# A change to a kernel

A Trainium2 kernel in Tile. Each change is traced through the code before it is run; then its result is given, and at the end why.

## The inputs

From the reference program:

~~~python
D_MODEL = 1024
BATCH = 1
SEQ = 256
DEPTH = 1
DEC_BATCH = 1
DEC_SEQ = 1024
PAST_LEN = 128
MIX_WIDTH = D_MODEL
MLA_WIDTH = MIX_WIDTH // 2
NA_WIDTH = MIX_WIDTH - MLA_WIDTH
MLA_HEADS = 8
MLA_V_DIM = MLA_WIDTH // MLA_HEADS
MLA_NOPE_DIM = 64
MLA_ROPE_DIM = 32
MLA_QK_DIM = MLA_NOPE_DIM + MLA_ROPE_DIM
Q_LORA_RANK = 384
KV_LORA_RANK = 256
ROPE_THETA = 10000.0
Q_BLOCK = 128
NA_HEADS = 8
NA_HEAD_DIM = NA_WIDTH // NA_HEADS
GRID_W = 64
NA_KH = 8
NA_KW = 16
IN_COLS = Q_LORA_RANK + KV_LORA_RANK + MLA_ROPE_DIM + 3 * NA_WIDTH
D_FF = int(math.ceil(8 * D_MODEL / 3 / 256)) * 256
EPS = 1e-6
NEG_INF = -1e30
kernel_name = "hymba_mla_natten_encoder"
_drawn_inputs = setup_inputs
def setup_inputs(seed: int = 0) -> dict:
    key = jax.random.key(seed)
    ks = jax.random.split(key, 20)
    f32 = jnp.float32
    def w(k, shape, fan_in):
        return jax.random.normal(k, shape, f32) * (fan_in ** -0.5)
    def gain(k, shape):
        return 1.0 + 0.05 * jax.random.normal(k, shape, f32)
    L = DEPTH
    return {
        "x_prompt": jax.random.normal(ks[0], (BATCH, SEQ, D_MODEL), f32),
        "x_sample": jax.random.normal(ks[1], (DEC_BATCH, DEC_SEQ, D_MODEL), f32),
        "attn_norm_g": gain(ks[2], (L, D_MODEL)),
        "w_in": w(ks[3], (L, D_MODEL, IN_COLS), D_MODEL),
        "q_norm_g": gain(ks[4], (L, Q_LORA_RANK)),
        "kv_norm_g": gain(ks[5], (L, KV_LORA_RANK)),
        "w_uq": w(ks[6], (L, Q_LORA_RANK, MLA_HEADS * MLA_QK_DIM), Q_LORA_RANK),
        "w_ukv": w(ks[7], (L, KV_LORA_RANK, MLA_HEADS * (MLA_NOPE_DIM + MLA_V_DIM)), KV_LORA_RANK),
        "na_rpb": 0.1 * jax.random.normal(ks[8], (L, NA_HEADS, 2 * NA_KH - 1, 2 * NA_KW - 1), f32),
        "mla_out_g": gain(ks[9], (L, MLA_WIDTH)),
        "na_out_g": gain(ks[10], (L, NA_WIDTH)),
        "w_o": w(ks[11], (L, MIX_WIDTH, D_MODEL), MIX_WIDTH),
        "ffn_norm_g": gain(ks[12], (L, D_MODEL)),
        "w_gate": w(ks[13], (L, D_MODEL, D_FF), D_MODEL),
        "w_up": w(ks[14], (L, D_MODEL, D_FF), D_MODEL),
        "w_down": w(ks[15], (L, D_FF, D_MODEL), D_FF),
        "final_norm_g": gain(ks[16], (D_MODEL,)),
    }
def setup_inputs(seed=0):
    import zlib
    import numpy as np
    out = dict(_drawn_inputs(seed))
    spreads = {}
    factors = {}
    for name, (base, spread) in spreads.items():
        noise = np.random.default_rng([zlib.crc32(name.encode()), seed]).standard_normal(out[name].shape)
        drawn = base * np.exp(spread * noise) if base else spread * noise
        out[name] = __import__('jax').numpy.asarray(drawn.astype(out[name].dtype))
    for name, factor in factors.items():
        out[name] = (out[name] * factor).astype(out[name].dtype)
    return out
~~~

## The kernel

This version passes the check below. Parts that the changes do not touch are left out, as marked.

~~~python
import math
from contextlib import ExitStack
import numpy as np
import concourse.bass as bass
import concourse.tile as tile
from concourse import mybir
from concourse.masks import make_identity
from concourse._compat import with_exitstack
F32 = mybir.dt.float32
F32R = mybir.dt.float32r
AF = mybir.ActivationFunctionType
ALU = mybir.AluOpType
AX = mybir.AxisListType
PSUM = bass.MemoryType.PSUM
P = 128
D = 1024
NTOK_P, NTOK_S = 256, 1024
NTOK = NTOK_P + NTOK_S
NT = NTOK // P
KC = D // P
QR, KVR, RD = 384, 256, 32
CW = QR + KVR + RD
HEADS = 8
PAIRS = HEADS // 2
DH = 64
DFF = 2816
NF = DFF // P
EPS = 1e-6
NEG = -1e30
QSCALE = 96 ** -0.5
NSCALE = 0.125
CHUNKS = ((0, 256), (256, 512), (768, 512))
@with_exitstack
def encoder_trunk(ctx: ExitStack, tc: tile.TileContext, x_tm, x_T, g_attn, w_c, w_v, w_qk,
                  g_q, g_kv, w_qn, w_qr, w_k, w_uv, rpb_s, rpb_p, g_mix, w_o, g_ffn,
                  w_gate, w_up, w_down, g_fin, cos_k, sin_k, m_int, m_edge,
                  m_prompt, y):
# ... lines 38 to 43 left out
    act_d = {m: [tc.dram_tile([P, NTOK // 2], F32, name=f"act{m}_d{f}") for f in range(NF // 2)]
             for m in range(1, 8)}
    xm_d = [tc.dram_tile([P, D], F32, name=f"xm_d{t}") for t in range(NT)]
    def pool(name, bufs=1, side=None, space=None):
        kw = {"reuse_waits": "tile"}
        if side:
            kw["side"] = side
        if space:
            kw["space"] = space
        return tc.alloc_tile_pool(name=name, bufs=bufs, **kw)
    def load(out, in_):
        nc.sync.dma_start(out=out, in_=in_)
    def store(out, in_):
        nc.scalar.dma_start(out=out, in_=in_)
    def store_p(out, in_):
        nc.gpsimd.dma_start(out=out, in_=in_)
    def store_r(out, in_):
        nc.scalar.dma_start(out=out.bitcast(F32), in_=in_.bitcast(F32))
    def load_r(out, in_):
        nc.sync.dma_start(out=out.bitcast(F32), in_=in_.bitcast(F32))
    const = pool("const")
    ctx.enter_context(tc.manual_schedule(engines={mybir.EngineType.SP}))
    ident = const.tile([P, P], F32, name="ident")
    make_identity(nc, ident)
    ones = const.tile([P, P], F32, name="ones")
    nc.vector.memset(ones, 1.0)
    mhalf = const.tile([P, 2], F32, name="mhalf")
    nc.vector.memset(mhalf, -0.5)
    def rstd_of(out, ss, n):
        w = out.shape[1]
        nc.gpsimd.tensor_scalar(out=out, in0=ss, scalar1=1.0 / n, scalar2=EPS,
                                op0=ALU.mult, op1=ALU.add)
        nc.gpsimd.tensor_tensor(out=out, in0=out, in1=mhalf[:, 0:w], op=ALU.pow)
    def split_w(hi, lo, raw):
        nc.gpsimd.tensor_scalar(out=hi, in0=raw, scalar1=1.0, scalar2=1.0, op0=ALU.mult,
                                op1=ALU.mult)
        nc.gpsimd.tensor_tensor(out=lo, in0=raw, in1=hi, op=ALU.subtract)
    def split_ps(hi, lo, ps):
        i = nc.scalar.copy(out=hi, in_=ps)
        nc.vector.tensor_sub(out=lo, in0=ps, in1=hi)
        return i.ins
    def split_ps_scaled(hi, lo, ps, s):
        nc.scalar.activation(hi, ps, AF.Copy, scale=s)
        nc.vector.scalar_tensor_tensor(out=lo, in0=ps, scalar=s, in1=hi,
                                       op0=ALU.mult, op1=ALU.subtract)
    def mm3(out, sh, sl, mh, ml, first, last, onto=False):
        kw = {"skip_group_check": True} if onto else {}
        nc.tensor.matmul(out, lhsT=sh, rhs=mh, start=first, stop=False, **kw)
        nc.tensor.matmul(out, lhsT=sh, rhs=ml, start=False, stop=False, **kw)
        return nc.tensor.matmul(out, lhsT=sl, rhs=mh, start=False, stop=last, **kw).ins
    p1 = pool("p1")
    hT_h = p1.tile([P, KC, NTOK], F32R, name="hT_h")
    hT_l = p1.tile([P, KC, NTOK], F32R, name="hT_l")
# ... lines 97 to 101 left out
    ga = p1.tile([P, KC], F32, name="ga")
    gq_b = ra.tile([P, QR + KVR], F32, name="gq_b")
    ck = ra.tile([P, NT, RD], F32, name="ck")
    sk = ra.tile([P, NT, RD], F32, name="sk")
    wr = ra.tile([P, 2, 3, 256], F32R, name="wr")
    wc, step = [], {}
    HOLD = {(0, 768): (7, 2), (1, 0): (8, 2), (1, 256): (9, 0), (1, 768): (9, 1)}
    NU = 3
    def split_g(h, l, raw, kc):
        nc.scalar.activation(h, raw, AF.Copy, scale=ga[:, kc:kc + 1])
        nc.vector.scalar_tensor_tensor(out=l, in0=raw, scalar=ga[:, kc:kc + 1], in1=h,
                                       op0=ALU.mult, op1=ALU.subtract)
    def load_wc(kc):
        nm = ("wqk_raw", "wqk_h", "wqk_l", "wqk_h", "wqk_l")
        raw = (rb.tile([P, KC, P], F32, name=nm[kc], bufs=1 if kc == 0 else 2)
               .rearrange("p a b -> p (a b)")[:, 0:CW] if kc < 5 else
               rx.tile([P, CW], F32, name="wc_raw", bufs=2))
        load(raw, w_c[kc])
        h = ra.tile([P, CW], F32R, name=f"wc_h{kc}")
        l = ra.tile([P, CW], F32R, name=f"wc_l{kc}")
        split_g(h, l, raw, kc)
        wc.append((h, l))
    def split_x(t, xT, q=None):
        ks = slice(0, KC) if q is None else slice(4 * q, 4 * q + 4)
        sl = (slice(None), ks, slice(t * P, (t + 1) * P))
        nc.scalar.copy(out=hT_h[sl], in_=xT[:, ks])
        nc.vector.tensor_sub(out=hT_l[sl], in0=xT[:, ks], in1=hT_h[sl])
    def load_half(t, xT, q):
        load(xT[:, 4 * q:4 * q + 4], x_T[t, :, 4 * q:4 * q + 4])
    def rms_x(t):
        x = rx.tile([P, D], F32, name="x", bufs=2)
        load(x, x_tm[t * P:(t + 1) * P, :])
        ss = ra.tile([P, 1], F32, name="ssx", bufs=2)
        nc.scalar.activation(x, x, AF.Square, accum_out=ss)
        r = ra.tile([P, 1], F32, name="rx", bufs=4)
        rstd_of(r, ss, D)
        return r
    def scale_x(t, xT, r):
        rm = ra.tile([P, P], F32, name="r_m", bufs=1)
        nc.gpsimd.tensor_scalar(out=rm, in0=ones, scalar1=r, scalar2=1.0, op0=ALU.mult,
                                op1=ALU.mult)
        rr = px.tile([P, P], F32, name="rr", bufs=2)
        nc.tensor.matmul(rr, lhsT=rm, rhs=ident, start=True, stop=True)
        nc.vector.tensor_mul(out=xT, in0=xT, in1=rr.unsqueeze(1).to_broadcast([P, KC, P]))
        split_x(t, xT)
    def norm_tile(t):
        xT = (rb.tile([P, KC, P], F32, name="wqk_h", bufs=2) if t in (3, 4) else
              rx.tile([P, KC, P], F32, name="xT", bufs=3))
        load(xT, x_T[t])
        scale_x(t, xT, rms_x(t))
    def latents(t, r0=None):
        ts_ = slice(t * P, (t + 1) * P)
        pq = pa.tile([P, QR], F32, name="lat", bufs=4)
        pk = pa.tile([P, QR], F32, name="lat", bufs=4)[:, 0:KVR + RD]
        for kc in range(KC):
            wh, wl = wc[kc]
            f, e = kc == 0, kc == KC - 1
            mm3(pq, hT_h[:, kc, ts_], hT_l[:, kc, ts_], wh[:, 0:QR], wl[:, 0:QR], f, e)
            mm3(pk, hT_h[:, kc, ts_], hT_l[:, kc, ts_], wh[:, QR:], wl[:, QR:], f, e)
        ss = ra.tile([P, 2], F32, name="ssc", bufs=2)
        r = ra.tile([P, 2], F32, name="rc", bufs=2)
        c = ra.tile([P, CW], F32, name="c", bufs=2)
        junk = ra.tile([P, QR], F32, name="junk")
        kr = c[:, QR + KVR:]
        t2 = ra.tile([P, RD], F32, name="kr_t", bufs=2)
# ... lines 167 to 169 left out
        else:
            nc.scalar.activation(c[:, 0:QR], pq, AF.Copy, scale=r0)
            nc.vector.tensor_scalar(out=c[:, QR:], in0=pk, scalar1=r0, scalar2=1.0,
                                    op0=ALU.mult, op1=ALU.mult)
        nc.gpsimd.tensor_tensor(out=t2[:, 0:16], in0=kr[:, 16:32], in1=sk[:, t, 0:16], op=ALU.mult)
        nc.gpsimd.tensor_tensor(out=t2[:, 16:32], in0=kr[:, 0:16], in1=sk[:, t, 16:32], op=ALU.mult)
        nc.gpsimd.tensor_tensor(out=kr, in0=kr, in1=ck[:, t], op=ALU.mult)
        nc.scalar.activation(junk, c[:, 0:QR], AF.Square, accum_out=ss[:, 0:1])
        nc.scalar.activation(junk[:, 0:KVR], c[:, QR:QR + KVR], AF.Square, accum_out=ss[:, 1:2])
        nc.gpsimd.tensor_scalar(out=r[:, 0:1], in0=ss[:, 0:1], scalar1=1.0 / QR, scalar2=EPS,
                                op0=ALU.mult, op1=ALU.add)
        nc.gpsimd.tensor_scalar(out=r[:, 1:2], in0=ss[:, 1:2], scalar1=1.0 / KVR, scalar2=EPS,
                                op0=ALU.mult, op1=ALU.add)
        nc.gpsimd.tensor_tensor(out=r, in0=r, in1=mhalf, op=ALU.pow)
        nc.vector.scalar_tensor_tensor(out=c[:, 0:QR], in0=c[:, 0:QR], scalar=r[:, 0:1],
                                       in1=gq_b[:, 0:QR], op0=ALU.mult, op1=ALU.mult)
        nc.vector.scalar_tensor_tensor(out=c[:, QR:QR + KVR], in0=c[:, QR:QR + KVR],
                                       scalar=r[:, 1:2], in1=gq_b[:, QR:],
                                       op0=ALU.mult, op1=ALU.mult)
        nc.gpsimd.tensor_tensor(out=kr, in0=kr, in1=t2, op=ALU.add)
        stg = ra.tile([P, 2, 6, P], F32R, name="stg", bufs=2)
        tq = pa.tile([P, 4, P], F32, name="trc")
# ... lines 192 to 194 left out
        tk = pa.tile([P, 4, P], F32, name="trc")
# ... lines 196 to 199 left out
        for s in range(2):
            store_r(cT_d[s, :, :, ts_].rearrange("c p t -> p c t"), stg[:, s, 0:5])
            store_r(kr_d[s, :, ts_], stg[0:RD, s, 5])
        return stg
    def load_wr():
        for c in range(3):
            raw = rx.tile([P, CW], F32, name="wc_raw", bufs=2)[:, 0:256]
            load(raw, w_qr[:, c])
            split_w(wr[:, 0, c], wr[:, 1, c], raw)
    def rope_q(t, stg):
        ts_ = slice(t * P, (t + 1) * P)
        bank = pa.tile([P, 512], F32, name="pr")
        pr = bank[:, 0:256]
# ... lines 213 to 215 left out
        t1 = ra.tile([P, HEADS, RD], F32, name="qr1", bufs=2)
        t2 = ra.tile([P, HEADS, RD], F32, name="qr2", bufs=2)
# ... lines 218 to 222 left out
        nc.vector.tensor_mul(out=t2[:, :, 16:32], in0=pv[:, :, 0:16],
                             in1=sb[:, :, 16:32].to_broadcast([P, HEADS, 16]))
        nc.gpsimd.tensor_tensor(out=t1, in0=t1, in1=t2, op=ALU.add)
        tr = bank[:, 256:].rearrange("p (g t) -> p g t", g=2)
        for g in range(2):
            step[t, 2] = nc.tensor.transpose(tr[:, g], t1[:, 4 * g:4 * g + 4].rearrange("p h d -> p (h d)"), ident).ins
        sr = ra.tile([P, 2, 2, P], F32R, name="sr", bufs=2)
        split_ps_scaled(sr[:, 0], sr[:, 1], tr, QSCALE)
        for s in range(2):
            store_r(rope_d[:, s, :, ts_].rearrange("g p t -> p g t"), sr[:, s])
    xu = [rx.tile([P, KC, P], F32, name="xT", bufs=3) for _ in range(NU)]
    load_half(0, xu[0], 0)
# ... lines 235 to 237 left out
    for kc in range(KC):
# ... lines 239 to 249 left out
    load_wr()
    for t in range(NT):
        if NU < t + 3 < NT:
            norm_tile(t + 3)
        stg = latents(t, ru[t] if t < NU else None)
        if t < NU:
            scale_x(t, xu[t], ru[t])
        if t + 3 == NT:
            rx.release()
            px.release()
# ... lines 260 to 264 left out
    def qk_weights(i):
        raw = rb.tile([P, KC, P], F32, name="wqk_raw")
        load(raw, w_qk[i])
        wh = rb.tile([P, KC, P], F32R, name="wqk_h", bufs=2)
        wl = rb.tile([P, KC, P], F32R, name="wqk_l", bufs=2)
        nc.gpsimd.tensor_tensor(out=raw, in0=raw, op=ALU.mult,
                                in1=ga.unsqueeze(2).to_broadcast([P, KC, P]))
        split_w(wh, wl, raw)
        wqk[i] = wh, wl
    def qk_ftile(i):
        wh, wl = wqk[i]
        dst = rq if (i // 2) % 2 == 0 else rc
        nm = "qk"[i % 2]
        ab = [dst.tile([P, NTOK], F32R, name=f"{nm}{x}") for x in "ab"]
        kl = dst.tile([P, NTOK], F32R, name="kl") if nm == "k" else None
        for c0, cn in CHUNKS:
            o = pj.tile([P, 512], F32, name="pj", bufs=2)[:, 0:cn]
# ... lines 282 to 288 left out
            for u in range(2):
                own, oth = slice(64 * u, 64 * u + 64), slice(64 - 64 * u, 128 - 64 * u)
                if nm == "q":
                    nc.scalar.activation(ab[u][own, sl], o[own], AF.Copy, scale=NSCALE)
                    nc.vector.scalar_tensor_tensor(out=ab[u][oth, sl], in0=o[own], scalar=NSCALE,
                                                   in1=ab[u][own, sl], op0=ALU.mult,
                                                   op1=ALU.subtract)
                else:
# ... lines 297 to 306 left out
    V = rV.tile([P, NT, 512], F32, name="V")
    rv = pool("rv", side="right")
    wv = []
    for kc in range(KC):
        raw = rv.tile([P, 512], F32, name="wv_raw", bufs=6)
        load(raw, w_v[kc])
        h = rv.tile([P, 512], F32R, name=f"wv_h{kc}")
        l = rv.tile([P, 512], F32R, name=f"wv_l{kc}")
        split_g(h, l, raw, kc)
        wv.append((h, l))
    for t in range(NT):
        ts_ = slice(t * P, (t + 1) * P)
        pv = pb.tile([P, 512], F32, name="na_t", bufs=2)
        for kc in range(KC):
            mm3(pv, hT_h[:, kc, ts_], hT_l[:, kc, ts_], wv[kc][0], wv[kc][1],
                kc == 0, kc == KC - 1)
        nc.scalar.copy(out=V[:, t], in_=pv)
# ... lines 324 to 328 left out
    mi_s = rcm.tile([P, 2, 384], F32, name="mi_s")
    mp_s = rcm.tile([P, 2, 256], F32, name="mp_s")
    load(mi_s[:, 0], m_int)
    load(mi_s[:, 1], m_edge)
    qz = [[rcm.tile([P, P], F32R, name=f"qz{hh}{n}") for n in range(2)] for hh in range(2)]
    for hh in range(2):
        for z in qz[hh]:
            nc.gpsimd.memset(z[64 - 64 * hh:128 - 64 * hh].bitcast(F32), 0.0)
    load(mp_s, m_prompt)
    def na_bias(p):
        g = rcm.tile([P, 16, 2, 24], F32, name="g_s")
# ... lines 340 to 344 left out
        if p < PAIRS - 1:
            bs = rc.tile([P, 2, 2, 384], F32, name="b_s")
            bs = [bs[:, hh] for hh in range(2)]
            bp = rc.tile([P, 2, 2, 256], F32, name="b_p")
        else:
            bs = [rb.tile([P, KC, P], F32, name="wqk_h", bufs=2).rearrange("p a b -> p (a b)")
                  [:, 0:768].rearrange("p (e n) -> p e n", e=2) for _ in range(2)]
            bp = rb.tile([P, 2, 2, 256], F32, name="wqk_raw")
        for hh in range(2):
            gv = g[:, :, hh, :].rearrange("p r (g j) -> p g r j", j=8)
            for e in range(2):
                for gg in range(3):
                    nc.gpsimd.tensor_tensor(
                        out=bs[hh][:, e, gg * P:(gg + 1) * P].rearrange("p (r j) -> p r j", j=8),
                        in0=gv[:, gg],
                        in1=mi_s[:, e, gg * P:(gg + 1) * P].rearrange("p (r j) -> p r j", j=8),
                        op=ALU.add)
        gp = rcm.tile([P, 2, 4, 2, 64], F32, name="g_p")
        lp = PAIRS * 7 * 254
        for T in range(2):
# ... lines 365 to 368 left out
            for hh in range(2):
                for u in range(2):
                    us = slice(u * P, (u + 1) * P)
                    nc.gpsimd.tensor_tensor(
                        out=bp[:, T, hh, us].rearrange("p (r c) -> p r c", r=4),
                        in0=gp[:, T, :, hh, 32 * u:32 * u + 32],
                        in1=mp_s[:, T, us].rearrange("p (r c) -> p r c", r=4), op=ALU.add)
        return bs, bp
    def na_pair(p, bs, bp):
        (qa, qb, _), (ka, kb, kl) = qk[2 * p], qk[2 * p + 1]
        units = [("s", j) for j in range(8)] + [("p", j) for j in range(2)]
        for n_unit, (kind, j) in enumerate(units):
# ... lines 381 to 389 left out
            l = rc.tile([P, 2], F32, name="na_l", bufs=3)
            nm = rc.tile([P, 2], F32, name="na_m", bufs=3)
            o = pb.tile([P, 2, DH], F32, name="na_o", bufs=2)
            for hh in range(2):
                hs = slice(64 * hh, 64 * hh + 64)
                s = pb.tile([P, 384], F32, name="na_s", bufs=2)[:, 0:n]
                qs, ks = slice(qt * P, qt * P + P), slice(k0, k0 + n)
                q, k = (qa, ka) if hh == 0 else (qb, kb)
                z = qz[hh][n_unit % 2]
                nc.gpsimd.tensor_copy(out=z[hs], in_=q[hs, qs])
                nc.tensor.matmul(s, lhsT=q[:, qs], rhs=k[:, ks], start=True, stop=False)
                nc.tensor.matmul(s, lhsT=z, rhs=kl[:, ks], start=False, stop=True)
# ... lines 402 to 409 left out
                sb = rc.tile([P, 384], F32, name="na_sb", bufs=4)[:, 0:n]
                nc.vector.tensor_tensor_reduce(out=sb, in0=s, in1=bias, scale=-1.0, scalar=3e38,
                                               op0=ALU.add, op1=ALU.min,
                                               accum_out=nm[:, hh:hh + 1])
                nc.scalar.activation(sb, sb, AF.Exp, scale=-1.0, bias=nm[:, hh:hh + 1],
                                     accum_out=l[:, hh:hh + 1])
                tp = pb.tile([P, 384], F32, name="na_t", bufs=2)[:, 0:n]
                for i in range(len(kts)):
                    nc.tensor.transpose(tp[:, i * P:(i + 1) * P], sb[:, i * P:(i + 1) * P], ident)
                pt = rc.tile([P, 384], F32, name="na_pt", bufs=3)[:, 0:n]
# ... lines 420 to 423 left out
                h = 2 * p + hh
                for i, kt in enumerate(kts):
                    nc.tensor.matmul(o[:, hh], lhsT=pt[:, i * P:(i + 1) * P],
                                     rhs=V[:, kt, h * DH:(h + 1) * DH],
                                     start=i == 0, stop=i == len(kts) - 1)
            r = rc.tile([P, 2], F32, name="na_r", bufs=3)
            nc.vector.reciprocal(r, l)
            bt = rc.tile([P, 2, DH], F32, name="na_b", bufs=4)
# ... lines 432 to 448 left out
    lstack, rslot = [], {}
    for nm in ("lc", "lw", "ke", "kp", "qp", "p2", "qA", "lv0"):
        rslot[nm] = pool(nm)
        lstack.append(rslot[nm])
    for nm in ("qC", "rp", "lv1", "ko", "qB"):
        rslot[nm] = pool(nm, side="right")
        lstack.append(rslot[nm])
    lc, lw, p2, rp = (rslot[nm] for nm in ("lc", "lw", "p2", "rp"))
    k_slot = [[rslot["k" + x].tile([P, 2, 1024], F32R, name=f"mk{i}{x}") for i in range(2)]
              for x in "eo"]
    q_slot = [[rslot["q" + x].tile([P, 2, 512], F32R, name=f"mq{i}{x}") for i in range(2)]
              for x in "ABC"]
    qp_slot = [rslot["qp"].tile([P, 2, 256], F32R, name=f"mqp{i}") for i in range(2)]
    kp_slot = [rslot["kp"].tile([P, 2, 256], F32R, name=f"mkp{i}") for i in range(2)]
# ... lines 463 to 466 left out
    def s_tile(which=None):
        i = s_count[0] % 2 if which is None else which
        s_count[0] = i + 1
        return (ppa, ppb)[i].tile([P, 1024], F32, name=f"S{i}")
    def small_w(src, n):
        raw = lw.tile([P, 512], F32, name="w2_raw", bufs=2)
        rv_ = raw[:, 0:n * P].rearrange("p (a b) -> p a b", b=P)
        load(rv_, src)
        w = lw.tile([P, 2, 3, P], F32R, name="w2", bufs=3)
        split_w(w[:, 0, 0:n], w[:, 1, 0:n], rv_)
        return w
    cT = [[None] * 5 for _ in range(2)]
    def load_cT(a, b, s):
        x = lc.tile([P, b - a, NTOK], F32R, name=f"cT{s}{a}")
        load_r(x, cT_d[s, a:b].rearrange("c p t -> p c t"))
        for c in range(a, b):
            cT[s][c] = x[:, c - a]
    vt, wv2 = {}, []
    def make_V():
        for t in list(range(2, NT)) + [0, 1]:
            ts_ = slice(t * P, (t + 1) * P)
            pv = pp.tile([P, 512], F32, name="o", bufs=2)
            for c in range(2):
                mm3(pv, cT[0][3 + c][:, ts_], cT[1][3 + c][:, ts_], wv2[c][:, 0], wv2[c][:, 1],
                    c == 0, c == 1)
            v = rslot[f"lv{t % 2}"].tile([P, HEADS, 2, DH], F32R, name=f"v{t}")
# ... lines 493 to 497 left out
    def zero_spare(x, i):
        rows = x[96:128] if i == 0 else x[0:32]
        for s in range(2):
            for a in range(0, x.shape[-1], min(512, x.shape[-1])):
                nc.gpsimd.memset(rows[:, s, a:a + min(512, x.shape[-1])].bitcast(F32), 0.0)
    def q_tile(p, i, ch):
        x = qp_slot[i] if ch == 0 else q_slot[(2 * p + ch - 1) % 3][i]
        r0, hrow = 64 - 32 * i, 32 * ((2 * p + i) % 4)
        a, n = CHUNKS[ch]
        load_r(x[r0:r0 + 32],
               rope_d[p // 2, :, hrow:hrow + 32, a:a + n].rearrange("s p t -> p s t"))
        return x
    def k_tile(p, i, ch):
        x = kp_slot[i] if ch == 0 else k_slot[p % 2][i]
        r0 = 64 - 32 * i
        a, n = ((0, 256), (256, 1024))[ch]
        if p < 2 and (ch == 1 or p == 0):
            load_r(x[r0:r0 + 32], kr_d[:, :, a:a + n].rearrange("s p t -> p s t"))
            zero_spare(x, i)
        return x
    def put_q(x, i, ps):
        rs = slice(64 * i, 64 * i + 64)
        split_ps_scaled(x[rs, 0], x[rs, 1], ps[rs], QSCALE)
    def passes(outs, w, c0, nk):
        for k in range(nk):
            for n, (i, m) in enumerate(((0, 0), (0, 1), (1, 0))):
                for o, a, w_ in outs:
                    nc.tensor.matmul(o, lhsT=w[:, i, k], rhs=cT[m][c0 + k][:, a:a + w_],
                                     start=k == 0 and n == 0, stop=k == nk - 1 and n == 2)
    def project_first():
# ... lines 528 to 531 left out
        K = [[k_tile(0, i, ch) for ch in range(2)] for i in range(2)]
        for s in range(2):
            load_cT(0, 3, s)
        for c in range(2):
            raw = lw.tile([P, 512], F32, name="w2_raw", bufs=2)
            load(raw, w_uv[c])
            wt = q_slot[2][c]
            split_w(wt[:, 0], wt[:, 1], raw)
            wv2.append(wt)
        Q = [[q_tile(0, i, ch) for ch in range(2)] for i in range(2)]
        for i in range(2):
# ... lines 543 to 560 left out
        return Q, K, wq
    cur = project_first()
    def project(w, c0, nk, parts=(0, 1, 2)):
        pS = s_tile()
        pP = pp.tile([P, 512], F32, name="o", bufs=2)[:, 0:256] if 0 in parts else None
        outs = [(pP, 0, 256), (pS[:, 0:512], 256, 512), (pS[:, 512:], 768, 512)]
        passes([outs[i] for i in parts], w, c0, nk)
        return pP, pS
    def project_pair(p):
        wq = small_w(w_qn[p], 3)
        wk = small_w(w_k[p], 2)
        K = [[k_tile(p, i, ch) for ch in range(2)] for i in range(2)]
        Q = [[q_tile(p, i, ch) for ch in range(2)] for i in range(2)]
# ... lines 574 to 584 left out
    def project_rest(p, Q, wq):
        for i in range(2):
            Q[i].append(q_tile(p, i, 2))
        _, pS = project(wq, 0, 3, (2,))
        for i in range(2):
            put_q(Q[i][2], i, pS[:, 512:])
    def attend(p, Q, K, c_lo, c_hi, sample, between=None):
# ... lines 592 to 597 left out
        for c in range(c_lo, c_hi):
            at = p2.tile([P, 2, P], F32, name="at", bufs=2)
            for i in range(2):
# ... lines 601 to 603 left out
                l = p2.tile([P, 2], F32, name="ml", bufs=3)
                nm = p2.tile([P, 2], F32, name="mm", bufs=3)
                if sample:
                    pt = [[rp.tile([P, 4, 256], F32R, name="PT", bufs=6) for _ in range(ngrp)]
                          for _ in range(2)]
                else:
                    both = rp.tile([P, 2, 2, 256], F32R, name="PT", bufs=6)
                    pt = [[both[:, 0]], [both[:, 1]]]
                for u in range(2):
                    us = slice(u * P, (u + 1) * P)
                    qs = slice(q0 + u * P, q0 + (u + 1) * P)
                    S = s_tile()[:, 0:ntok]
                    for a in range(0, ntok, step):
                        mm3(S[:, a:a + step], q[:, 0, qs], q[:, 1, qs],
                            k[:, 0, a:a + step], k[:, 1, a:a + step], True, True)
                    nc.vector.reduce_max(out=nm[:, u:u + 1], in_=S, axis=AX.X, negate=True)
                    ex = p2.tile([P, 1024], F32, name="ex", bufs=2)[:, 0:ntok]
                    nc.scalar.activation(ex, S, AF.Exp, bias=nm[:, u:u + 1], scale=1.0,
                                         accum_out=l[:, u:u + 1])
                    for g in range(ngrp):
                        tp = pp.tile([P, 4, P], F32, name="tp", bufs=2)[:, 0:gk]
# ... lines 625 to 631 left out
                oT = pp.tile([P, 512], F32, name="o", bufs=2)[:, 0:256]
# ... lines 633 to 639 left out
                os_ = p2.tile([P, 256], F32, name="os", bufs=2)
                last_os[0] = nc.scalar.copy(out=os_, in_=oT).ins
                op = pp.tile([P, 512], F32, name="o", bufs=2)[:, 0:256]
# ... lines 643 to 645 left out
                ob = p2.tile([P, 2, 2, DH], F32, name="ob", bufs=2)
                nc.scalar.copy(out=ob.rearrange("p u s d -> p (u s d)"), in_=op)
                r = p2.tile([P, 2], F32, name="mr", bufs=3)
                nc.vector.reciprocal(r, l)
                nc.gpsimd.tensor_tensor(out=ob[:, :, 0], in0=ob[:, :, 0], in1=ob[:, :, 1],
                                        op=ALU.add)
                nc.gpsimd.tensor_tensor(out=at[:, :, i * DH:(i + 1) * DH], in0=ob[:, :, 0],
                                        in1=r.unsqueeze(2).to_broadcast([P, 2, DH]),
                                        op=ALU.mult)
            row = base + c * 256
            store(a_d[row:row + 256, p * P:(p + 1) * P].rearrange("(u t) f -> t u f", u=2), at)
    for p in range(PAIRS):
        attend(p, cur[0], cur[1], 0, 1, True, make_V if p == 0 else None)
        if p == 0:
            project_rest(0, cur[0], cur[2])
        attend(p, cur[0], cur[1], 0, 1, False)
        nxt = project_pair(p + 1) if p + 1 < PAIRS else None
        attend(p, cur[0], cur[1], 1, 2, True)
        if nxt:
            project_rest(p + 1, nxt[0], nxt[2])
        attend(p, cur[0], cur[1], 2, 4, True)
        cur = nxt
    for x in reversed(lstack):
        x.release()
    ppb.release()
    pp.release()
    ppa.release()
    NQ = NTOK // 2
    NS = NQ // 2
    rS = pool("rS", side="right")
    rY = pool("rY", side="right")
    rA = pool("rA", side="right")
    rB = pool("rB", side="right")
    S = {}
    for m in (1, 2):
        x = rS.tile([P, 2, 4, NQ], F32R, name=f"S{m}")
        S[m] = [x[:, 0], x[:, 1]]
    R = {b: (rA if b[0] == "1" else rB).tile([P, 4, NQ], F32, name="zA" if b[0] == "1" else "zB",
                                             bufs=2) for b in ("11", "12", "21", "22")}
    rw, rt0, rm, rt1, rxm = r3 = [pool(nm) for nm in ("r3w", "r3t0", "r3m", "r3t1", "r3x")]
    po = pool("po", space=PSUM, side="right")
    gm = rm.tile([P, KC], F32, name="gm")
    gf = rm.tile([P, KC], F32, name="gf")
    load(gm, g_mix)
    load(gf, g_ffn)
    wo = []
    for kc in range(KC):
        raw = rm.tile([P, D], F32, name="m", bufs=3)
        load(raw, w_o[kc])
        wt = rw.tile([P, 2, D], F32R, name=f"wo{kc}")
        nc.gpsimd.tensor_scalar(out=raw, in0=raw, scalar1=gm[:, kc:kc + 1], scalar2=1.0,
                                op0=ALU.mult, op1=ALU.mult)
        split_w(wt[:, 0], wt[:, 1], raw)
        wo.append(wt)
    def mix_in(t):
        ts_ = slice(t * P, (t + 1) * P)
        mx = rm.tile([P, D], F32, name="m", bufs=3)
        load(mx[:, 0:512], a_d[ts_, :])
        load(mx[:, 512:], b_d[ts_, :])
        x = rxm.tile([P, D], F32, name="x", bufs=2)
        load(x, x_tm[ts_, :])
        mn = rm.tile([P, D], F32, name="m", bufs=3)
        ss = rm.tile([P, 2], F32, name="ssm", bufs=2)
        r = rm.tile([P, 2], F32, name="rm", bufs=2)
        for i in range(2):
            hs = slice(i * 512, (i + 1) * 512)
            nc.scalar.activation(mn[:, hs], mx[:, hs], AF.Square, accum_out=ss[:, i:i + 1])
        rstd_of(r, ss, 512)
        for i in range(2):
            hs = slice(i * 512, (i + 1) * 512)
            nc.gpsimd.tensor_scalar(out=mn[:, hs], in0=mx[:, hs], scalar1=r[:, i:i + 1],
                                    scalar2=1.0, op0=ALU.mult, op1=ALU.mult)
        mT = (rt1 if t % 2 else rt0).tile([P, 2, KC, P], F32R, name=f"mT{t % 2}")
        for q in range(2):
            tr = po.tile([P, 4, P], F32, name="trm", bufs=1)
            for i in range(4):
                kc = 4 * q + i
                nc.tensor.transpose(tr[:, i], mn[:, kc * P:(kc + 1) * P], ident)
            last_split[0] = split_ps(mT[:, 0, 4 * q:4 * q + 4], mT[:, 1, 4 * q:4 * q + 4], tr)
        return mT, x
    def out_proj(t, mT, x):
        for hf in range(2):
            hs = slice(hf * 512, (hf + 1) * 512)
            ps = po.tile([P, 512], F32, name="po", bufs=2)
            for kc in range(KC):
                last = mm3(ps, mT[:, 0, kc], mT[:, 1, kc], wo[kc][:, 0, hs], wo[kc][:, 1, hs],
                           kc == 0, kc == KC - 1)
            nc.vector.tensor_add(out=x[:, hs], in0=ps, in1=x[:, hs])
        return last
    def ffn_in(t, x):
        h2 = rm.tile([P, D], F32, name="m", bufs=3)
        ss = rm.tile([P, 1], F32, name="ssh", bufs=2)
        r = rm.tile([P, 1], F32, name="rh", bufs=2)
        nc.scalar.activation(h2, x, AF.Square, accum_out=ss)
        store(xm_d[t], x)
        rstd_of(r, ss, D)
        nc.vector.tensor_scalar(out=h2, in0=x, scalar1=r, scalar2=1.0, op0=ALU.mult,
                                op1=ALU.mult)
        c0 = (t % 5) * P
        cs = slice(c0, c0 + P)
        tr = []
        for q in range(2):
            tr.append(po.tile([P, 4, P], F32, name="trm" if t >= NT - 2 and q else "trh", bufs=1))
            for i in range(4):
                kc = 4 * q + i
                nc.tensor.transpose(tr[q][:, i], h2[:, kc * P:(kc + 1) * P], ident)
            o = R[f"{q + 1}{t // 5 + 1}"]
            if q == 0:
                nc.vector.tensor_mul(out=o[:, :, cs], in0=tr[q],
                                     in1=gf[:, 0:4].unsqueeze(2).to_broadcast([P, 4, P]))
            else:
                for i in range(4):
                    nc.scalar.activation(o[:, i, cs], tr[q][:, i], AF.Copy,
                                         scale=gf[:, 4 + i:5 + i])
        if t < 5:
            split_S(1, cs)
            split_S(2, cs)
            return
        nm = ("A21", "A22", "sum", "sum", "A12")[t - 5]
        T2[t - 5] = rY.tile([P, 4, P], F32, name=nm, bufs=2 if nm == "sum" else 1)
        eng = nc.vector if t == NT - 1 else nc.gpsimd
        difference(eng, R["11"][:, :, cs], R["12"][:, :, cs], R["11"][:, :, cs])
        difference(eng, T2[t - 5], R["22"][:, :, cs], R["11"][:, :, cs])
        if t < NT - 2:
            differences(eng, t)
    def difference(eng, out, a, b):
        eng.tensor_tensor(out=out, in0=a, in1=b, op=ALU.subtract)
    def differences(eng, t):
        cs = slice((t % 5) * P, (t % 5 + 1) * P)
        difference(eng, R["12"][:, :, cs], R["22"][:, :, cs], R["12"][:, :, cs])
        difference(eng, R["21"][:, :, cs], R["21"][:, :, cs], T2[t - 5])
    SRC = {1: R["11"], 2: R["21"], 7: R["12"], 4: R["21"], 5: R["11"], 3: R["22"]}
    T2 = {}
    def split_S(m, cs, src=None):
        src = SRC[m][:, :, cs] if src is None else src
        i0 = nc.scalar.copy(out=S[m][0][:, :, cs], in_=src)
        i1 = nc.vector.tensor_sub(out=S[m][1][:, :, cs], in0=src, in1=S[m][0][:, :, cs])
        return i0.ins, i1.ins
    def split_A(raw):
        hi = rY.tile([P, 4, P], F32R, name="wc", bufs=6)
        lo = rY.tile([P, 4, P], F32R, name="wc", bufs=6)
        i0 = nc.scalar.copy(out=hi, in_=raw)
        i1 = nc.gpsimd.tensor_tensor(out=lo, in0=raw, in1=hi, op=ALU.subtract)
        return hi, lo, i0.ins, i1.ins
    def load_A(i, fp, b, out=None):
        if out is None:
            out = rY.tile([P, 4, P], F32, name=f"A{b}", bufs=2 if b == "11" else 1)
        load(out, src[i][fp, int(b[0]) - 1, int(b[1]) - 1])
        return out
    def sum_A(out, a, b, op=ALU.subtract):
        nc.gpsimd.tensor_tensor(out=out, in0=a, in1=b, op=op)
    def operand(A, m, s2=None, s4=None):
        if m == 6:
            A["s1"] = rY.tile([P, 4, P], F32, name="sum", bufs=2)
            A["s2"] = rY.tile([P, 4, P], F32, name="sum", bufs=2) if s2 is None else s2
            sum_A(A["s1"], A["21"], A["22"], ALU.add)
            sum_A(A["s2"], A["s1"], A["11"])
            w = split_A(A["s2"])
            if s4:
                A["s4"] = rY.tile([P, 4, P], F32, name=s4)
            else:
                A["s4"] = A["s2"]
            sum_A(A["s4"], A["12"], A["s2"])
            return w
        if m == 7:
            sum_A(A["21"], A["11"], A["21"])
        return split_A(A[{1: "11", 2: "12", 7: "21", 4: "22", 5: "s1", 3: "s4"}[m]])
    src = (w_gate, w_up)
    pm = [pool("pm0", space=PSUM)]
    cur = mix_in(0)
    A0, w0 = ({}, {}), {}
    for t in range(NT):
        with tc.issue_after(last_split[0]):
            nxt = mix_in(t + 1) if t + 1 < NT else None
        if t == 6:
            for m, i, b in ((1, 0, "11"), (2, 0, "12"), (1, 1, "11")):
                A0[i][b] = load_A(i, 0, b)
                w0[m, i] = operand(A0[i], m)
        if t == 7:
            A0[1]["12"] = load_A(1, 0, "12")
        last_mm = out_proj(t, *cur)
        ffn_in(t, cur[1])
        cur = nxt
    for x in reversed(r3):
        x.release()
    po.release()
    pm.append(pool("pm1", space=PSUM, side="right"))
    SEQ = (1, 2, 6, 7, 4, 5, 3)
    CHAIN = {2: 1, 4: 7, 3: 5}
    M_OUT = {1: ((0, 1), None), 2: ((0, 0), None), 6: ((0, 1), (0, 1)), 7: ((1, 1), (0, 1)),
             4: ((1, 0), (0, 1)), 5: ((1, 1), (1, 1)), 3: ((0, 1), (0, 1))}
    DONE = {2: (0, 0), 4: (1, 0), 5: (1, 1), 3: (0, 1)}
    l4 = [pool("l4a"), pool("l4z"), pool("l4b")]
    def product(C, w, m, s, held, bank=None, hold=None):
        bank = s if bank is None else bank
        if m not in CHAIN:
            held[s] = pm[bank].tile([P, 512], F32, name=f"M{bank}", bufs=4)[:, 0:NS]
        ps = held[s]
        cs = slice(s * NS, (s + 1) * NS)
        for kc in range(4):
            mm3(ps, w[0][:, kc], w[1][:, kc], S[m][0][:, kc, cs], S[m][1][:, kc, cs],
                kc == 0 and m not in CHAIN, kc == 3, m in CHAIN)
        o, a = [x and C[:, x[0], x[1] * NQ + s * NS:x[1] * NQ + (s + 1) * NS] for x in M_OUT[m]]
        if a is None:
            with ExitStack() as es:
                if hold is not None:
                    es.enter_context(tc.issue_after(hold))
                nc.scalar.copy(out=o, in_=ps)
        else:
            nc.vector.tensor_add(out=o, in0=ps, in1=a)
    ACT_OP = {3: ("11",), 4: ("22",), 2: ("21", ALU.add, "22"), 7: ("12", ALU.subtract, "22"),
              1: ("11", ALU.add, "22"), 6: ("21", ALU.subtract, "11"),
              5: ("11", ALU.add, "12")}
    AFTER = {4: (3, 5), 5: (4, 7, 1), 3: (2, 6)}
    INTO = {2: "21", 1: "22", 5: "12"}
# ... lines 861 to 869 left out
        def block(X, b):
            T, fi = int(b[0]) - 1, int(b[1]) - 1
            return X[:, fi, T * NQ:(T + 1) * NQ]
# ... lines 873 to 879 left out
    def build_S(m, after):
        pl, nm = {6: (l4[0], "S6"), 3: (rA, "zA")}.get(m, (l4[2], f"S{m}"))
        S[m] = [pl.tile([P, 4, NQ], F32R, name=nm, bufs=2) for x in "hl"]
        cuts = [(slice(n * P, (n + 1) * P), T2[n]) for n in range(5)] if m == 6 else [
            (slice(s * NS, (s + 1) * NS), None) for s in range(2)]
        for cs, from_ in cuts:
            with ExitStack() as es:
                for ins in after:
                    es.enter_context(tc.issue_after(ins))
                after = split_S(m, cs, from_)
        return after
    def split_f(o, raw):
        nc.scalar.copy(out=o[:, 0], in_=raw)
        nc.vector.tensor_sub(out=o[:, 1], in0=raw, in1=o[:, 0])
    NH = NF // 2
    EARLY = 4
    ops, w_ring, a_ring = {}, [], []
    def down_first():
        ring = rS.tile([P, 5, 2, 512], F32R, name="S1")
        w_ring.extend(ring[:, n] for n in range(5))
        ring = rS.tile([P, 4, 2, NQ], F32R, name="S2")
        a_ring.extend(ring[:, n] for n in range(4))
        z = rB.tile([P, 4, NQ], F32, name="zB", bufs=2)
        for f in range(EARLY):
            nm = ("A11", "A12", "A11", "A21")[f]
            raw = rY.tile([P, 4, P], F32, name=nm,
                          bufs=2 if nm == "A11" else 1).rearrange("p a b -> p (a b)")
            load(raw, w_down[2 * f + 1 + NF])
            load(z[:, f], act_d[5][f])
# ... lines 909 to 911 left out
    with tc.issue_after(build_S(6, ())[1]):
        for t in (NT - 2, NT - 1):
            differences(nc.vector, t)
    for fp in range(NF // 2):
        zp, zn = (rB, "zB") if fp % 2 else (l4[1], "z")
        G, U = C = [zp.tile([P, 2, NTOK], F32, name=zn, bufs=2) for _ in range(2)]
        held = ({}, {})
        if fp == 0:
            spare = [l4[2].tile([P, 4, NQ], F32R, name="S5", bufs=2).bitcast(F32)
                     .rearrange("p a b -> p (a b)").rearrange("p (n a b) -> p n a b", n=5, b=P)
                     for _ in range(2)]
            at = [spare[n // 5][:, n % 5] for n in range(8)]
            for n, (b, i) in enumerate((("21", 0), ("22", 0), ("21", 1), ("22", 1), ("12", 0),
                                        ("12", 1))):
                A0[i][b] = load_A(i, 0, b, at[n]) if b != "12" or i == 0 else A0[i][b]
            hold = None
            for i, m in ((0, 1), (0, 2), (1, 1), (1, 2)):
# ... lines 929 to 934 left out
                for s in range(2):
                    with tc.issue_after(last_mm):
                        product(C[i], w0[m, i], m, s, held[i], 0, hold)
            w6.append(operand(A0[1], 6, at[7], "A22"))
            for n, m in enumerate(SEQ[2:]):
                w = w6 if m == 6 else [operand(A0[i], m) for i in range(2)]
                if m != 3:
# ... lines 942 to 949 left out
        else:
            for i in range(2):
                A = {b: load_A(i, fp, b) for b in ("11", "12", "21", "22")}
# ... lines 953 to 966 left out
    NLAST = 5
    l5x, l5r = l5 = [pool("l5x"), pool("l5r")]
    r5a, r5b = r5 = [pool(nm, side="right") for nm in ("r5a", "r5b")]
    pd = pool("pd", space=PSUM)
    xs, wraw = {}, {}
    gl_b = r5a.tile([P, D], F32, name="gl_b")
    halves = r5a.tile([P, 5], F32, name="halves")
    a_ring.append(r5b.tile([P, 2, NQ], F32R, name="ah"))
    B_OP = {1: ("11", ALU.add, "22"), 3: ("12", ALU.subtract, "22"), 6: ("11", ALU.add, "12"),
            5: ("22",), 2: ("11",), 4: ("21", ALU.subtract, "11"), 7: ("21", ALU.add, "22")}
    def load_w(m, f):
# ... lines 978 to 981 left out
        if ("t", dh, f) not in wraw:
            pl = l5r if dh == 1 and f < NH - 1 else r5a
            wraw["t", dh, f] = pl.tile([P, 2, 512], F32, name=f"w{dh}_{f}")
        t = wraw["t", dh, f]
        ks = sorted(int(b[0]) - 1 for b in bs if int(b[1]) - 1 == dh)
        at = 2 * f + NF * dh
# ... lines 988 to 993 left out
    def load_a(m, f):
        araw[m, f] = r5b.tile([P, NQ], F32, name="as", bufs=4)
        load(araw[m, f], act_d[m][f])
    def act_operand(m, f):
        h = a_ring[steps.index((m, f)) % 5]
        split_f(h, araw.pop((m, f)))
        return h
    def w_operand(m, f):
        src = [wraw[b, f] for b in B_OP[m] if isinstance(b, str)]
        raw = src[0]
        if len(src) == 2:
            raw = r5b.tile([P, 512], F32, name="ws", bufs=2)
            nc.vector.tensor_tensor(out=raw, in0=src[0], in1=src[1], op=B_OP[m][1])
        w = w_ring[steps.index((m, f)) % 5]
        split_f(w, raw)
        return w
    def put(m, t, ps):
        for b, sign in D_OUT[m]:
            T, hf = int(b[0]) - 1, int(b[1]) - 1
            o = xs[5 * T + t][:, hf * 512:(hf + 1) * 512]
            if sign == 1:
                nc.vector.tensor_add(out=o, in0=ps, in1=o)
            else:
                nc.vector.tensor_sub(out=o, in0=o, in1=ps)
    def final(n):
        x = xs[n]
        yo = r5a.tile([P, D], F32, name="yo", bufs=2)
        ss = r5a.tile([P, 1], F32, name="ssy", bufs=3)
        r = r5a.tile([P, 1], F32, name="ry", bufs=3)
        nc.scalar.activation(yo, x, AF.Square, accum_out=ss)
        rstd_of(r, ss, D)
        nc.vector.scalar_tensor_tensor(out=yo, in0=x, scalar=r, in1=gl_b,
                                       op0=ALU.mult, op1=ALU.mult)
        store(y[n * P:(n + 1) * P, :], yo)
    def prepare(n, junk):
        x, half = xs[n], halves[:, n:n + 1]
        nc.scalar.activation(junk, x[:, 512:], AF.Square, accum_out=half)
        nc.gpsimd.tensor_tensor(out=x[:, 512:], in0=x[:, 512:], in1=gl_b[:, 512:], op=ALU.mult)
    def final_half(n):
        x, half = xs[n], halves[:, n:n + 1]
        yo = l5r.tile([P, 2, 512], F32, name=f"w1_{n}").rearrange("p a b -> p (a b)")
        ss = r5a.tile([P, 1], F32, name="ssy", bufs=3)
        r = r5a.tile([P, 1], F32, name="ry", bufs=3)
        nc.scalar.activation(yo[:, 0:512], x[:, 0:512], AF.Square, accum_out=ss)
        nc.gpsimd.tensor_tensor(out=ss, in0=ss, in1=half, op=ALU.add)
        rstd_of(r, ss, D)
        nc.vector.scalar_tensor_tensor(out=yo[:, 0:512], in0=x[:, 0:512], scalar=r,
                                       in1=gl_b[:, 0:512], op0=ALU.mult, op1=ALU.mult)
        nc.scalar.activation(yo[:, 512:], x[:, 512:], AF.Copy, scale=r)
        load(y[n * P:(n + 1) * P, 0:512], yo[:, 0:512])
        store(y[n * P:(n + 1) * P, 512:], yo[:, 512:])
    D_OUT = {1: (("11", 1), ("22", 1)), 2: (("21", 1), ("22", -1)), 3: (("12", 1), ("22", 1)),
# ... lines 1046 to 1048 left out
    AHEAD, LOADED = 2, 6
    steps = [(m, f) for m in SEQ2 for f in range(NH)]
    def fetch(m, f):
        if (m, f) not in ops:
            ops[m, f] = act_operand(m, f), w_operand(m, f)
    def bring(m, f):
# ... lines 1055 to 1060 left out
        at = 6 if m == 5 else 2
        if at <= f < at + 5 and m in (5, 3, 1):
            n = f - at + (0 if m == 5 else 5)
            if m != 1:
                xs[n] = l5x.tile([P, D], F32, name="x5", bufs=10)
# ... lines 1066 to 1073 left out
    for i, (m, f) in enumerate(steps):
# ... lines 1075 to 1078 left out
        if f == 0:
            ps = [pd.tile([P, 512], F32, name="d", bufs=8) for _ in range(5)]
# ... lines 1081 to 1083 left out
        for t in range(5):
            ts_ = slice(t * P, (t + 1) * P)
            for g in group:
                h, w = ops[m, g]
                mm3(ps[t], h[:, 0, ts_], h[:, 1, ts_], w[:, 0], w[:, 1], g == 0, g == NH - 1)
            if f == NH - 1:
                put(m, t, ps[t])
# ... lines 1091 to 1103 left out
def _order():
    p = np.arange(NTOK_P).reshape(4, 2, 32).transpose(1, 0, 2).reshape(-1)
    s = np.arange(NTOK_S).reshape(16, 8, 8).transpose(1, 0, 2).reshape(-1)
    return p, s
def _constants():
# ... lines 1109 to 1115 left out
    out = {
        "cos_k": c2.reshape(NT, P, RD).transpose(1, 0, 2),
        "sin_k": s2.reshape(NT, P, RD).transpose(1, 0, 2),
    }
    r, i = np.arange(16), np.arange(8)
# ... lines 1121 to 1129 left out
    kc = ((np.arange(256) // P) * 32 + np.arange(256) % 32).reshape(1, 1, 256)
# ... lines 1131 to 1133 left out
def _layout(inp):
# ... lines 1135 to 1139 left out
    f = {}
    f["x_tm"] = np.concatenate([a["x_prompt"][0][po], a["x_sample"][0][so]], axis=0)
    f["x_T"] = f["x_tm"].reshape(NT, P, KC, P).transpose(0, 3, 2, 1)
    f["g_attn"] = a["attn_norm_g"][0].reshape(KC, P).T
    f["w_c"] = w_in[:, :CW].reshape(KC, P, CW)
# ... lines 1145 to 1158 left out
    f["g_mix"] = np.concatenate([a["mla_out_g"][0], a["na_out_g"][0]]).reshape(KC, P).T
    f["w_o"] = a["w_o"][0].reshape(KC, P, D)
    f["g_ffn"] = a["ffn_norm_g"][0].reshape(KC, P).T
    f["w_gate"] = a["w_gate"][0].reshape(2, 4, P, NF // 2, 2, P).transpose(3, 4, 0, 2, 1, 5)
# ... lines 1163 to 1167 left out
_ORDER = ["x_tm", "x_T", "g_attn", "w_c", "w_v", "w_qk", "g_q", "g_kv", "w_qn", "w_qr", "w_k", "w_uv",
          "rpb_s", "rpb_p", "g_mix", "w_o", "g_ffn", "w_gate", "w_up", "w_down", "g_fin",
          "cos_k", "sin_k", "m_int", "m_edge", "m_prompt"]
def kernel(**inputs):
# ... lines 1172 to 1176 left out
    for name in _ORDER:
        arrays[f"in_{name}_dram"] = f[name]
        args.append(nc.dram_tensor(f"in_{name}_dram", f[name].shape,
                                   mybir.dt.from_np(f[name].dtype), kind="ExternalInput").ap())
    args.append(nc.dram_tensor("out_0_dram", (NTOK, D), F32, kind="ExternalOutput").ap())
# ... lines 1182 to 1192 left out
~~~

## The check

Each version is built for the chip and then run in the instruction-level simulator with its race detector on. The run must end, and the outputs must be finite and agree with the reference within bounds. A version can fail by a data race, a semaphore race, a deadlock, NaN or inf, wrong values, a read of memory that it has not written, or a refusal by the build. The simulator fills memory that was never written with NaN and refuses most reads of bytes that still belong to an earlier tile. Tile gives a tile its slot at its first write; tiles of one tag take their slots in the order in which the code first writes them, while other ready work may be reordered; a deadlock over slots is found when the kernel is built. The race detector takes semaphore waits and drains, with what follows from them, as order. Queue order serves between TensorE's matmuls and transposes, except in the row-tile case below; on another engine it does not order a compute instruction's write after an earlier compute instruction's read, whatever the distance. It also counts as data races, when nothing orders them, two engines on one PSUM bank and 32-partition quadrant, reads included; two matmuls from different row tiles of one tiling mode into one bank and quadrant; and two Pool instructions in which different Q7 cores both read or both write the same 16 partitions, the cores being counted from each operand's start partition. A wait on an engine's compute instruction covers its earlier compute instructions. Most reads of SBUF or PSUM bytes last written under another tensor's name are refused, padding included.

## Change 1, to the kernel above

~~~diff
--- before.py
+++ after.py
@@ -689,21 +689,21 @@
     load(gm, g_mix)
     load(gf, g_ffn)
     wo = []
-    for kc in range(KC):
-        raw = rm.tile([P, D], F32, name="m", bufs=3)
-        load(raw, w_o[kc])
-        wt = rw.tile([P, 2, D], F32R, name=f"wo{kc}")
-        nc.gpsimd.tensor_scalar(out=raw, in0=raw, scalar1=gm[:, kc:kc + 1], scalar2=1.0,
-                                op0=ALU.mult, op1=ALU.mult)
-        split_w(wt[:, 0], wt[:, 1], raw)
-        wo.append(wt)
+    def load_wo(n, pl, nm):
+        raws = pl.tile([P, 2, D], F32, name=nm)
+        load(raws, w_o[2 * n:2 * n + 2].rearrange("n p d -> p n d"))
+        for j in range(2):
+            kc, raw = 2 * n + j, raws[:, j]
+            nc.gpsimd.tensor_scalar(out=raw, in0=raw, scalar1=gm[:, kc:kc + 1], scalar2=1.0,
+                                    op0=ALU.mult, op1=ALU.mult)
+            wt = rw.tile([P, 2, D], F32R, name=f"wo{kc}")
+            split_w(wt[:, 0], wt[:, 1], raw)
+            wo.append(wt)
     def mix_in(t):
         ts_ = slice(t * P, (t + 1) * P)
         mx = rm.tile([P, D], F32, name="m", bufs=3)
         load(mx[:, 0:512], a_d[ts_, :])
         load(mx[:, 512:], b_d[ts_, :])
-        x = rxm.tile([P, D], F32, name="x", bufs=2)
-        load(x, x_tm[ts_, :])
         mn = rm.tile([P, D], F32, name="m", bufs=3)
         ss = rm.tile([P, 2], F32, name="ssm", bufs=2)
         r = rm.tile([P, 2], F32, name="rm", bufs=2)
@@ -715,6 +715,8 @@
             hs = slice(i * 512, (i + 1) * 512)
             nc.gpsimd.tensor_scalar(out=mn[:, hs], in0=mx[:, hs], scalar1=r[:, i:i + 1],
                                     scalar2=1.0, op0=ALU.mult, op1=ALU.mult)
+        return mn
+    def mix_T(t, mn):
         mT = (rt1 if t % 2 else rt0).tile([P, 2, KC, P], F32R, name=f"mT{t % 2}")
         for q in range(2):
             tr = po.tile([P, 4, P], F32, name="trm", bufs=1)
@@ -722,7 +724,11 @@
                 kc = 4 * q + i
                 nc.tensor.transpose(tr[:, i], mn[:, kc * P:(kc + 1) * P], ident)
             last_split[0] = split_ps(mT[:, 0, 4 * q:4 * q + 4], mT[:, 1, 4 * q:4 * q + 4], tr)
-        return mT, x
+        return mT
+    def load_x(t):
+        x = rxm.tile([P, D], F32, name="x", bufs=2)
+        load(x, x_tm[t * P:(t + 1) * P, :])
+        return x
     def out_proj(t, mT, x):
         for hf in range(2):
             hs = slice(hf * 512, (hf + 1) * 512)
@@ -813,18 +819,22 @@
     src = (w_gate, w_up)
     pm = [pool("pm0", space=PSUM)]
     cur = mix_in(0)
+    for n, (pl, nm) in enumerate(((rw, "wo6"), (rw, "wo7"), (rw, "wo6"), (rt0, "mT0"))):
+        load_wo(n, pl, nm)
+    cur = mix_T(0, cur)
     A0, w0 = ({}, {}), {}
     for t in range(NT):
         with tc.issue_after(last_split[0]):
-            nxt = mix_in(t + 1) if t + 1 < NT else None
+            nxt = mix_T(t + 1, mix_in(t + 1)) if t + 1 < NT else None
         if t == 6:
             for m, i, b in ((1, 0, "11"), (2, 0, "12"), (1, 1, "11")):
                 A0[i][b] = load_A(i, 0, b)
                 w0[m, i] = operand(A0[i], m)
         if t == 7:
             A0[1]["12"] = load_A(1, 0, "12")
-        last_mm = out_proj(t, *cur)
-        ffn_in(t, cur[1])
+        x = load_x(t)
+        last_mm = out_proj(t, cur, x)
+        ffn_in(t, x)
         cur = nxt
     for x in reversed(r3):
         x.release()
~~~

### Trace

1. The hunks, in order.
- Hunk 1: the `w_o` loop, which staged each chunk in `rm` tag "m", becomes `load_wo(n, pl, nm)`. It loads two chunks into `raws` [P, 2, D] F32 under tag `nm`, scales each by `gm` on GpSimd, and splits it into `wt`, tag `wo{kc}` in `rw`. The load of `x` leaves `mix_in`.
- Hunk 2: `mix_in` returns `mn`; the transposes move to `mix_T`, tags `mT0`/`mT1` and PSUM tag "trm".
- Hunk 3: new `load_x`, tag "x" in `rxm`, bufs=2.
- Hunk 4: `mix_in(0)`, four `load_wo` calls with staging tags wo6, wo7, wo6, mT0, then `mix_T(0, cur)`; `load_x(t)` comes just before `out_proj`.

2. Shapes and operands of `load_wo`. `raws` is 2 × 1024 × 4 = 8192 bytes per partition. `wt` [P, 2, D] F32R is 8192 bytes, and `mT` [P, 2, 8, 128] F32R is 8192 bytes. No slot grows. The source `w_o[2n:2n+2].rearrange("n p d -> p n d")` is rearranged on the DRAM side, with partitions on dim 0 of the SBUF side and rows of 4096 contiguous bytes. Both sides are F32, so the SP queue needs no cast. The GpSimd instructions touch SBUF only, all operands starting at partition 0, so each Q7 core stays on its own 16 partitions. `kc = 2n + j` runs 0..7, and `wo` is filled in that order, matching `wo[kc]` in `out_proj`.

3. Slot counts. `pool(name, bufs=1, ...)` makes `rw` and `rt0`, and neither `raws` nor `wt` nor `mT` passes `bufs`. Tags wo6, wo7 and mT0 have one slot each. The order of first writes per tag:
- wo6: raws(n=0), raws(n=2), wt(kc=6).
- wo7: raws(n=1), wt(kc=7).
- mT0: raws(n=3), mT(t=0), mT(t=2), and so on.

4. Does any tile wait for a slot whose release needs that tile? Trip by trip:
- n=0: raws takes wo6. Its readers are the scale and `split_w` for kc 0 and 1, writing tags wo0 and wo1, which are free. The slot returns after `lo = raw - hi` of kc 1.
- n=1: raws takes wo7; readers write wo2 and wo3, both free.
- n=2: raws needs wo6, released by n=0's GpSimd work. That work needs the n=0 load and `gm`, both earlier on SP. Readers write wo4 and wo5.
- n=3: raws takes mT0, with no earlier holder. kc=6 writes `wt` under wo6, whose holder raws(n=2) is finished by the kc 5 split, earlier on the same GpSimd queue. kc=7 writes under wo7, whose holder finished at kc 3.

The choice of mT0 for n=3 keeps the staging tile from being its own destination tag. The chain has no cycle.

5. mT(0) against raws(n=3). `mix_T(0, cur)` first writes mT0 by `nc.scalar.copy(out=hi, in_=ps)`. It waits for the release after the kc 7 split. That split depends on the n=3 load and on step 4, none of which needs ScalarE or TensorE work of `mix_T`. The code order also puts raws(n=3) before mT(0), since `mix_T` is called after the loop.

6. The SP queue keeps code order under `manual_schedule`. The order is: gm, gf, mx(0) twice, raws 0..3, mx(1) twice, x(0), mx(2), x(1). Can a load stall on something behind it? raws(n=2) stalls on GpSimd work for n=0. GpSimd also carries `rstd_of` and the `mn` scaling of `mix_in(0)`, which need only the mx(0) loads, ahead on SP, and the ScalarE squares. If the scheduler lifts `mix_in(1)` work, it can only place it after its producers, the mx(1) loads, which come after raws(3).

7. Tag "m", three slots, now without the eight weight tiles. First writes: mx0, mn0, mx1, mn1, h2(0), mx2, mn2, h2(1).
- mx0 and mn0 take two slots; mx1 takes the third.
- mn1 needs mx0 free, which happens after `mix_in(0)` scales.
- h2(0) needs mn0 or mx1 free. mn0 is read last by the transposes of `mix_T(0)`: q=1 needs "trm" back from the q=0 split, which needs mT0, available by step 5.
- Middle trip t=4: mx5 is written with at most mn4 and h2(3) live; mn4 frees at `mix_T(4)`, h2(3) at its transposes in `ffn_in(3)`. Neither needs a later SP load: x(3) precedes mx5 on SP.
- Last trip t=9: only h2(9) is allocated.

8. The moved `x` load. x(t) is issued after mx(t+1) and needs the slot of x(t−2), last read by `store(xm_d[t], x)` and the `tensor_scalar` in `ffn_in(t−2)`, both earlier in code. `out_proj(t, cur, x)` adds into `x[:, hs]` after the full load of rows t·128..t·128+127, the same rows as before. At t=6 the `load_A` calls now precede x(6) on SP. They use tags A11 (two slots, two tiles) and A12 (one tile), so none waits at t=6. At t=7, `load_A(1, 0, "12")` needs A12 back from A0[0]["12"]. Its readers `split_A` at t=6 write "wc", six tiles in six slots. Is A0[0]["12"] read later? The `fp == 0` block reassigns it: for b == "12" and i == 0, `load_A(i, 0, b, at[n])` loads a fresh copy. The first tile is therefore read only at t=6, the slot frees, and x(7) follows. T2[4], named "A12", is written at t=9, and its position relative to these is unchanged by the diff.

9. Reads under the right name. `wt(6)` takes bytes last written as raws(n=2), but `split_w` writes both halves `wt[:, 0]` and `wt[:, 1]` whole before `mm3` reads them. mT(0) is written whole by q=0 and q=1, kc 0..7, hi and lo. Each `raws` is written whole by its DMA. The write-after-read on slot reuse (GpSimd read, then DMA, GpSimd, ScalarE or VectorE write) hangs on the tile release. The closest case is GpSimd writing `wt(6)` after its own read of raws(n=2) at kc 5, where queue order alone would not serve; the release of that tile depends on all its accessors.

10. `issue_after(last_split[0])`. `mix_T(0, cur)` sets `last_split[0]` before the loop, so t=0 has a valid instruction. The block holds `mix_in(t+1)` and `mix_T(t+1)`, the same ScalarE instructions as before. The definition of `last_split` is in lines left out. PSUM tags "trm", "trh" and "po" keep their order of use.

11. One tag holds F32 and F32R tiles. The rounding to F32R still happens at `split_w`'s write into `wt`, and no matmul reads `raws`. Values are the same arithmetic: `raw * gm`, hi, lo.

12. No cycle, unwritten read or unordered access was found. The riskiest new access is `wt(6)` entering the single wo6 slot behind raws(n=2). It is closed by the order of the tuple, which stages n=3 in `(rt0, "mT0")` and finishes raws(n=2) at kc 5. The forecast is a pass.

Verdict before the run: it passes the check (chance of passing: 85 in 100).

### Result

The version passed the check.

## Why change 1 passed

A near version deadlocked:

~~~text
DeadlockException: Deadlock detected!
Tile mT0_8095 (needed by I-8096, InstDMACopy from kernel.py::55) is waiting for a slot of tag 'mT0' (without tag= or offset=, a tile's tag is its name) of pool 'r3t0' (bufs=1); all of that tag's slots are held by mT0_8050.
If the tiles on a line above must be live at the same time, raise bufs= for their tag or give some of them another tag.
  line 1189, in kernel: with tile.TileContext(nc, schedule_with_timeline_sim=True) as tc:
~~~

From that version to this one:

~~~diff
--- before.py
+++ after.py
@@ -716,4 +716,6 @@
             nc.gpsimd.tensor_scalar(out=mn[:, hs], in0=mx[:, hs], scalar1=r[:, i:i + 1],
                                     scalar2=1.0, op0=ALU.mult, op1=ALU.mult)
+        return mn
+    def mix_T(t, mn):
         mT = (rt1 if t % 2 else rt0).tile([P, 2, KC, P], F32R, name=f"mT{t % 2}")
         for q in range(2):
@@ -820,8 +822,9 @@
     for n, (pl, nm) in enumerate(((rw, "wo6"), (rw, "wo7"), (rw, "wo6"), (rt0, "mT0"))):
         load_wo(n, pl, nm)
+    cur = mix_T(0, cur)
     A0, w0 = ({}, {}), {}
     for t in range(NT):
         with tc.issue_after(last_split[0]):
-            nxt = mix_in(t + 1) if t + 1 < NT else None
+            nxt = mix_T(t + 1, mix_in(t + 1)) if t + 1 < NT else None
         if t == 6:
             for m, i, b in ((1, 0, "11"), (2, 0, "12"), (1, 1, "11")):
~~~

The change borrows single-slot tags as staging for `w_o`, and the tightest loan is `(rt0, "mT0")` for n=3. The rule comes from the check's description and the message: tiles of one tag are first written in code order, and pool 'r3t0' has bufs=1, so the staging tile must be written and released before mT(0) takes the slot.

The line `cur = mix_T(0, cur)`, placed after the `load_wo` loop, keeps that order. The order in mT0 is `raws` of n=3, then mT(0). `raws` is last read by the `split_w` of kc=7, which needs nothing from `mix_T`.

In the near version `mix_in` still contained the transposes, so `cur = mix_in(0)` wrote mT(0) before the loop. The message shows mT0_8095, needed by the DMA I-8096, waiting for the slot held by mT0_8050. Line 55 is the `nc.sync.dma_start` of `load`, and the only mT0 tile written by a DMA is `raws` of n=3; the only mT0 tile written before it is mT(0), so that is the holder. mT(0) is released only after `out_proj(0)`, whose `mm3` reads `wo[6]` and `wo[7]`, and those are split from the `raws` that is waiting. That cycle is found at build time and gives no program.

The kernel before the change staged `w_o` under tag "m", so mT0 held only `mT` tiles. The pass is a simulator result; the chip was not run.

The trace in hindsight. Step 5 decided it: "the code order also puts raws(n=3) before mT(0), since `mix_T` is called after the loop". Steps 3 and 4 supplied the slot orders and the acyclic chain through wo6 and wo7. The closing step ranked `wt(6)` as riskiest; the near version failed on mT0 instead. Step 9 rested on the release of a tile depending on all its accessors; the run, with the race detector on, settles that slot reuse was ordered. Step 10 rested on the left-out definition of `last_split`; step 8's claim about later reads of A0[0]["12"] rests on the printed reassignment, which comes before the left-out lines of the `fp == 0` block.

To carry over. When a staging tile borrows a bufs=1 tag, list the tag's first writes in code order and check that each holder's last reader needs nothing produced from a later tile of that tag.
